# Two transformer layers: FFN, latent attention plus retention, FFN

A Trainium2 kernel in Tile, and a series of changes to it. Each change is traced through the code, then its result is given.

The kernel keeps the activations transposed in `xt`, eight slices of 128 features by 256 tokens, and streams packed weights in units through `emit_unit`, which loads `raw` by DMA and splits it into F32R `hi` and `lo` parts. `block` multiplies `hi` by both halves of a split activation and `lo` by the high half, accumulating in one 2 KiB PSUM bank whose two column halves `residual` adds to `x[d]`. Each layer runs a gated FFN of 22 blocks, a mixing stage with latent softmax attention and retention, and a second FFN; `prep` and `prep_sq` make the next stage's operands as each output slice finishes. PSUM holds two `mm2` tiles of two banks, two `aux` tiles and two `sS` tiles, eight banks in all. Tile derives the semaphores and slot releases from the tile accesses, and accumulating matmuls follow their program order on TensorE.

## The inputs

The reference program's inputs, by name, type and shape:

~~~text
x: float32 [1, 256, 1024]
positions: int32 [1, 256]
ffn1_norm: float32 [2, 1024]
ffn1_w_gate: float32 [2, 1024, 2816]
ffn1_w_up: float32 [2, 1024, 2816]
ffn1_w_down: float32 [2, 2816, 1024]
mix_norm: float32 [2, 1024]
w_in: float32 [2, 1024, 2464]
ret_head_norm: float32 [2, 4, 128]
q_lat_norm: float32 [2, 256]
w_uq: float32 [2, 256, 768]
kv_lat_norm: float32 [2, 128]
w_ukv: float32 [2, 128, 1024]
qn_nope: float32 [2, 64]
qn_rope: float32 [2, 32]
kn_nope: float32 [2, 64]
kn_rope: float32 [2, 32]
w_o: float32 [2, 1024, 1024]
ffn2_norm: float32 [2, 1024]
ffn2_w_gate: float32 [2, 1024, 2816]
ffn2_w_up: float32 [2, 1024, 2816]
ffn2_w_down: float32 [2, 2816, 1024]
~~~

## The kernel

This version passes the check below.

~~~python
import math
from contextlib import ExitStack
import numpy as np
import concourse.bacc as _bacc
import concourse.bass as bass
import concourse.tile as tile
from concourse import mybir
from concourse._compat import with_exitstack
from concourse.bass_utils import run_bass_kernel_spmd
from concourse.masks import make_identity
F32 = mybir.dt.float32
F32R = mybir.dt.float32r
I32 = mybir.dt.int32
AF = mybir.ActivationFunctionType
ALU = mybir.AluOpType
AX = mybir.AxisListType
P = 128
L = 2
D = 1024
KD = 8
S = 256
NT = 2
F = 2816
NF = 22
RH = 4
MH = 8
NOPE = 64
ROPE = 32
QK = NOPE + ROPE
EPS = 1e-6
SCALE = float(np.float32(QK) ** np.float32(-0.5))
NIF = 80
UW = 1024
RQ_SPLIT = [(0, 1, 2, 3), (4,), (5, 6, 7)]
RG_SPLIT = [(0, 1, 2, 3, 4), (5, 6, 7)]
C_MASK = 0
C_DEC = C_MASK + 384
C_INV = C_DEC + RH * 384
C_N3 = C_INV + NIF
C_N24 = C_N3 + 6
CW = C_N24 + 24
G_F1, G_MIX, G_F2, G_QL, G_KL, G_RH, G_QN, G_KN = 0, 8, 16, 24, 26, 27, 31, 32
GC = 33
GR = GC + 2 * ROPE
FFN_WIDTHS = [UW] * (2 * NF + NF)
WIDTHS = (FFN_WIDTHS + [2 * 416] * 4 + [UW] * 4 + [768] * 2 + [UW] + [UW] * 12 + [UW] * 8 + FFN_WIDTHS) * L
W_LAYER = sum(WIDTHS) // L
DN_ORDER = ([(d, k) for d in range(2) for k in range(NF - 2)] + [(d, k) for d in range(2) for k in (NF - 2, NF - 1)]
            + [(d, k) for d in range(2, KD) for k in range(NF)])
WO_ORDER = [(0, 0), (1, 0), (2, 0), (0, 1), (1, 1), (2, 1), (3, 0), (3, 1)]
def _short(v, bits):
    m, e = math.frexp(v)
    return math.ldexp(round(math.ldexp(m, bits)), e - bits)
@with_exitstack
def body(ctx: ExitStack, tc, xT_d, pos_d, cst_d, gn_d, w_d, out_d):
    nc = tc.nc
    const = ctx.enter_context(tc.tile_pool(name="const", bufs=1))
    wp = ctx.enter_context(tc.tile_pool(name="wp", bufs=3))
    xp = ctx.enter_context(tc.tile_pool(name="xp", bufs=1))
    hp = ctx.enter_context(tc.tile_pool(name="hp", bufs=1))
    tp = ctx.enter_context(tc.tile_pool(name="tp", bufs=2))
    ap = ctx.enter_context(tc.tile_pool(name="ap", bufs=1))
    sp = ctx.enter_context(tc.tile_pool(name="sp", bufs=2))
    mm2 = ctx.enter_context(tc.tile_pool(name="mm2", bufs=2, space=bass.MemoryType.PSUM))
    aux = ctx.enter_context(tc.tile_pool(name="aux", bufs=2, space=bass.MemoryType.PSUM))
    def ps2(name):
        return mm2.tile([P, 2, 512], F32, tag="mm2", name=name)
    def psS(name):
        return aux.tile([P, 512], F32, tag="sS", name=name)
    def ps1(name):
        return aux.tile([P, 512], F32, tag="aux", name=name)
    mm = nc.tensor.matmul
    tt = nc.vector.tensor_tensor
    stt = nc.vector.scalar_tensor_tensor
    ts = nc.vector.tensor_scalar
    act = nc.scalar.activation
    def split(h, lo, x, gain=None):
        if gain is None:
            act(out=h, in_=x, func=AF.Copy)
            tt(out=lo, in0=x, in1=h.bitcast(F32), op=ALU.subtract)
        else:
            act(out=h, in_=x, func=AF.Copy, scale=gain)
            stt(out=lo, in0=x, scalar=gain, in1=h.bitcast(F32), op0=ALU.mult, op1=ALU.subtract)
    units = []
    emitted = []
    off = [0]
    def add_unit(ncols, pieces=1, gains=None):
        units.append((off[0], ncols, pieces, gains))
        off[0] += ncols
        return len(units) - 1
    def emit_unit():
        o, n, pieces, gains = units[len(emitted)]
        i = len(emitted)
        assert n == WIDTHS[i]
        src = w_d[o * P:(o + n) * P].rearrange("(p c) -> p c", p=P)
        raw = wp.tile([P, UW], F32, tag="raw", name=f"raw{i}", bufs=4)
        hi = wp.tile([P, UW], F32R, tag="whi", name=f"whi{i}", bufs=7)
        lo = wp.tile([P, UW], F32R, tag="wlo", name=f"wlo{i}", bufs=7)
        step = n // pieces
        dstep = step if i < 4 else n
        for c in range(0, n, dstep):
            nc.sync.dma_start(out=raw[:, c:c + dstep], in_=src[:, c:c + dstep])
            if i == 0 and c == 0:
                nc.sync.dma_start(out=gn, in_=gn_d)
            if i < 2:
                xs = slice(UW * i + c, UW * i + c + dstep)
                nc.sync.dma_start(out=xt[:, xs], in_=xT_d[:, xs])
        segs = gains or [(c, step, None) for c in range(0, n, step)]
        for c, w, g in segs:
            split(hi[:, c:c + w], lo[:, c:c + w], raw[:, c:c + w], g)
        emitted.append((hi, lo))
    def get(i, ahead=2):
        while len(emitted) <= min(i + ahead, len(units) - 1):
            emit_unit()
        return emitted[i]
    xt = xp.tile([P, KD * S], F32, tag="x", name="x")
    x = [xt[:, d * S:(d + 1) * S] for d in range(KD)]
    gn = const.tile([P, L, GR], F32, name="gn")
    cst = const.tile([P, CW], F32, name="cst")
    posi = const.tile([P, NT], I32, name="posi")
    ident = const.tile([P, P], F32, name="ident")
    ones = const.tile([P, P], F32, name="ones")
    mhalf = const.tile([P, 8], F32, name="mhalf")
    plan = []
    for l in range(L):
        e = {}
        def ffn_units(first):
            gu = [add_unit(UW, 2 if first and f < 4 else 1) for f in range(2 * NF)]
            dn = [add_unit(UW) for _ in range(22)]
            return gu, dn
        e["f1"] = ffn_units(l == 0)
        e["ckq"] = [add_unit(2 * 416) for _ in range(4)]
        e["rq"] = [add_unit(UW) for _ in range(4)]
        gcol = lambda c: gn[:, l, c:c + 1]
        e["uq"] = [add_unit(768, 1, [(0, 768, gcol(G_QL + j))]) for j in range(2)]
        e["ukv"] = add_unit(1024, 1, [(0, 1024, gcol(G_KL))])
        for r in ("rg", "rk", "rv"):
            e[r] = [add_unit(UW) for _ in range(4)]
        hg = [(256 * j, 256, gcol(G_RH + j)) for j in range(RH)]
        e["wo"] = [add_unit(UW, 1, hg if half else None) for _, half in WO_ORDER]
        e["f2"] = ffn_units(False)
        plan.append(e)
    class Norm:
        pass
    def prep(d, st, gcol):
        xhl = hp.tile([P, 2, S], F32R, tag=f"xhl{d}", name=f"xhl{d}")
        split(xhl[:, 0], xhl[:, 1], x[d], gcol)
        st.xhl.append(xhl)
    def prep_sq(d, st, pool=False):
        sq = tp.tile([P, S], F32, tag="sq", name="sq", bufs=3)
        if pool:
            nc.gpsimd.tensor_tensor(out=sq, in0=x[d], in1=x[d], op=ALU.mult)
        else:
            act(out=sq, in_=x[d], func=AF.Square)
        if d == 0:
            st.acc = sq
        else:
            acc = tp.tile([P, S], F32, tag="acc", name="acc")
            (nc.gpsimd.tensor_tensor if pool else tt)(out=acc, in0=st.acc, in1=sq, op=ALU.add)
            st.acc = acc
    def new_norm():
        st = Norm()
        st.xhl = []
        return st
    def rsqrt(dst, src, k):
        if k <= 8:
            nc.gpsimd.tensor_tensor(out=dst, in0=src, in1=mhalf[:, :k], op=ALU.pow)
            return
        ts(out=dst.bitcast(I32), in0=src.bitcast(I32), scalar1=-0.5, scalar2=float(0x5F3759DF), op0=ALU.mult, op1=ALU.add)
        a = sp.tile([P, 48], F32, tag="nwa", name="nwa", bufs=1)[:, :k]
        b = sp.tile([P, 48], F32, tag="nwb", name="nwb", bufs=1)[:, :k]
        for _ in range(3):
            tt(out=a, in0=dst, in1=dst, op=ALU.mult)
            stt(out=b, in0=a, scalar=-0.5, in1=src, op0=ALU.mult, op1=ALU.mult)
            last = stt(out=dst, in0=b, scalar=1.5, in1=dst, op0=ALU.add, op1=ALU.mult)
        return last
    def rstd_of(st):
        ps = ps1("ss")
        for t in range(NT):
            tok = slice(t * P, (t + 1) * P)
            mm(out=ps[:, t:t + 1], lhsT=st.acc[:, tok], rhs=ones[:, 0:1], start=True, stop=True)
        ms = sp.tile([P, NT], F32, tag="ms", name="ms")
        ts(out=ms, in0=ps[:, :NT], scalar1=1.0 / D, scalar2=EPS, op0=ALU.mult, op1=ALU.add)
        st.ms = ms
    def rstd_rows(st):
        st.rstd = sp.tile([P, NT], F32, tag="rstd", name="rstd")
        rsqrt(st.rstd, st.ms, NT)
        st.dg = sp.tile([P, NT, P], F32, tag="dg", name="dg", bufs=1)
        for t in range(NT):
            ts(out=st.dg[:, t], in0=ident, scalar1=st.rstd[:, t:t + 1], scalar2=None, op0=ALU.mult)
    def rstd_bc(st):
        pb = ps1("rb")
        mm(out=pb[:, :S], lhsT=ones, rhs=st.dg.rearrange("p t c -> p (t c)"), start=True, stop=True)
        st.rbc = sp.tile([P, S], F32, tag="rbc", name="rbc", bufs=1)
        act(out=st.rbc, in_=pb[:, :S], func=AF.Copy)
    def block(ps, hi, lo, xhl, k, last):
        if k == 0:
            mm(out=ps, lhsT=hi, rhs=xhl.rearrange("p a s -> p (a s)"), start=True, stop=False)
            mm(out=ps[:, :S], lhsT=lo, rhs=xhl[:, 0], start=False, stop=False)
        else:
            mm(out=ps[:, :S], lhsT=lo, rhs=xhl[:, 0], start=False, stop=False)
            return mm(out=ps, lhsT=hi, rhs=xhl.rearrange("p a s -> p (a s)"), start=False, stop=last)
    def residual(d, ps, alpha):
        x1 = tp.tile([P, S], F32, tag="x1", name="x1")
        if alpha == 1.0:
            tt(out=x1, in0=ps[:, :S], in1=x[d], op=ALU.add)
            tt(out=x[d], in0=ps[:, S:], in1=x1, op=ALU.add)
        else:
            stt(out=x1, in0=ps[:, :S], scalar=alpha, in1=x[d], op0=ALU.mult, op1=ALU.add)
            stt(out=x[d], in0=ps[:, S:], scalar=alpha, in1=x1, op0=ALU.mult, op1=ALU.add)
    def ffn(st, gu, dn, nxt, gnext, first=False):
        h = []
        pgu = {}
        def gu_mm(f, ks=range(KD)):
            if f not in pgu:
                pgu[f] = ps2(f"gu{f}")
            ps = pgu[f]
            for k in ks:
                hi, lo = get(gu[2 * f + k // 4])
                for j in range(2):
                    c = slice((k % 4 * 2 + j) * P, (k % 4 * 2 + j + 1) * P)
                    m = block(ps[:, j], hi[:, c], lo[:, c], st.xhl[k], k, k == KD - 1)
            return m
        held = {}
        def gu_sum(f):
            ps = pgu.pop(f)
            a = tp.tile([P, 2, S], F32, tag="ga", name="ga")
            act(out=a, in_=ps[:, :, :S], func=AF.Copy)
            t = tp.tile([P, 2, S], F32, tag="gt", name="gt")
            tt(out=t, in0=ps[:, :, S:], in1=a, op=ALU.add)
            held[f] = t
        def gu_evict(f):
            if f not in held:
                gu_sum(f)
            t = held.pop(f)
            tt(out=t, in0=t, in1=st.rbc.unsqueeze(1).broadcast_to([P, 2, S]), op=ALU.mult)
            s = tp.tile([P, S], F32, tag="gs", name="gs")
            act(out=s, in_=t[:, 0], func=AF.Silu)
            hf = tp.tile([P, S], F32, tag="gh", name="gh")
            tt(out=hf, in0=s, in1=t[:, 1], op=ALU.mult)
            if f % 2 == 0:
                h.append(hp.tile([P, 2, 2, S], F32R, tag=f"h{f // 2}", name=f"h{f}"))
            hh = h[f // 2]
            split(hh[:, f % 2, 0], hh[:, f % 2, 1], hf)
        gu_mm(0)
        if first:
            m = gu_mm(1, range(6))
            with tc.issue_after(m.ins):
                rstd_of(st)
            rstd_rows(st)
            gu_mm(1, range(6, KD))
            gu_sum(0)
            m = gu_mm(2, range(3))
            with tc.issue_after(m.ins):
                rstd_bc(st)
            gu_evict(0)
            gu_evict(1)
            gu_mm(2, range(3, KD))
            gu_evict(2)
        else:
            rstd_of(st)
            rstd_rows(st)
            gu_mm(1, range(2))
            rstd_bc(st)
            gu_evict(0)
            gu_mm(1, range(2, KD))
            gu_evict(1)
        for f in range(3 if first else 2, NF):
            gu_mm(f)
            gu_evict(f)
        pss = {}
        for b, (d, k) in enumerate(DN_ORDER):
            if k == 0:
                pss[d] = (psS if d % 2 else ps1)(f"dn{d}")
            hi, lo = get(dn[b // 8])
            c = slice((b % 8) * P, (b % 8 + 1) * P)
            hk = h[k // 2][:, k % 2]
            if nxt is None and d == KD - 1:
                o = pss[d][:, :S]
                mm(out=o, lhsT=hi[:, c], rhs=hk[:, 0], start=(k == 0), stop=False)
                mm(out=o, lhsT=lo[:, c], rhs=hk[:, 0], start=False, stop=False)
                mm(out=o, lhsT=hi[:, c], rhs=hk[:, 1], start=False, stop=(k == NF - 1))
                if k == NF - 1:
                    stt(out=x[d], in0=o, scalar=0.5, in1=x[d], op0=ALU.mult, op1=ALU.add)
                    nc.sync.dma_start(out=out_d[d], in_=x[d])
                continue
            block(pss[d], hi[:, c], lo[:, c], hk, k, k == NF - 1)
            if k < NF - 1:
                continue
            residual(d, pss[d], 0.5)
            if nxt is not None:
                prep(d, nxt, gnext(d))
                prep_sq(d, nxt)
            else:
                nc.sync.dma_start(out=out_d[d], in_=x[d])
    def rope_tables():
        pf = const.tile([P, NT], F32, name="pf")
        nc.vector.tensor_copy(out=pf, in_=posi)
        two_pi = 2.0 * math.pi
        T1 = two_pi * 128.0
        a1 = _short(T1, 12)
        a2 = round((T1 - a1) * 2.0 ** 14) / 2.0 ** 14
        a3 = T1 - a1 - a2
        b1 = _short(two_pi, 12)
        b2 = two_pi - b1
        magic = 1.5 * 2.0 ** 23
        lim = 3.1415925
        cs = const.tile([P, 2, NT, NIF], F32, name="cs")
        ang = ap.tile([P, NT, NIF], F32, tag="rt0", name="ang")
        k1 = ap.tile([P, NT, NIF], F32, tag="rt1", name="k1")
        k2 = ap.tile([P, NT, NIF], F32, tag="rt2", name="k2")
        rr = ap.tile([P, 2, NT, NIF], F32, tag="rt3", name="rr")
        for t in range(NT):
            ts(out=ang[:, t], in0=cst[:, C_INV:C_INV + NIF], scalar1=pf[:, t:t + 1], scalar2=None, op0=ALU.mult)
        def rnd(k, src, period):
            ts(out=k, in0=src, scalar1=1.0 / period, scalar2=magic, op0=ALU.mult, op1=ALU.add)
            ts(out=k, in0=k, scalar1=magic, scalar2=None, op0=ALU.subtract)
        def sub(dst, k, c, src):
            stt(out=dst, in0=k, scalar=-c, in1=src, op0=ALU.mult, op1=ALU.add)
        rnd(k1, ang, T1)
        sub(ang, k1, a1, ang)
        sub(ang, k1, a2, ang)
        sub(k2, k1, a3, ang)
        rnd(k2, k2, two_pi)
        sub(ang, k2, b1, ang)
        sub(ang, k2, b2, ang)
        r = rr[:, 1]
        sub(r, k1, a3, ang)
        for edge, op, way in ((math.pi, ALU.is_gt, 1.0), (-math.pi, ALU.is_lt, -1.0)):
            ts(out=k1, in0=r, scalar1=edge, scalar2=None, op0=op)
            sub(r, k1, way * b1, r)
            sub(r, k1, way * b2, r)
        ts(out=r, in0=r, scalar1=lim, scalar2=-lim, op0=ALU.min, op1=ALU.max)
        stt(out=rr[:, 0], in0=r, scalar=-1.0, in1=r, op0=ALU.mult, op1=ALU.max)
        ts(out=rr[:, 0], in0=rr[:, 0], scalar1=-1.0, scalar2=math.pi / 2, op0=ALU.mult, op1=ALU.add)
        act(out=cs, in_=rr, func=AF.Sin)
        return cs
    def mix(l, st, e, cs, nxt, gnext):
        gcol = lambda c: gn[:, l, c:c + 1]
        def proj(us, width, ps, ks=range(KD), ahead=5):
            for k in ks:
                hi, lo = get(us[k // 2], ahead)
                c = slice((k % 2) * width, (k % 2 + 1) * width)
                for t in range(NT):
                    tok = slice(t * P, (t + 1) * P)
                    xh, xl = st.xhl[k][:, 0, tok], st.xhl[k][:, 1, tok]
                    o = ps[:, t, :width]
                    mm(out=o, lhsT=xh, rhs=hi[:, c], start=(k == 0), stop=False)
                    mm(out=o, lhsT=xh, rhs=lo[:, c], start=False, stop=False)
                    mm(out=o, lhsT=xl, rhs=hi[:, c], start=False, stop=(k == KD - 1))
            return ps
        pc = proj(e["ckq"], 416, ps2("ckq"))
        rstd_of(st)
        sv = sp.tile([P, 4, NT], F32, tag="sv", name="sv")
        ss = sp.tile([P, 3, NT], F32, tag="ss3", name="ss3")
        segs = ((0, 256), (256, 384), (384, 416))
        for t in range(NT):
            junk = tp.tile([P, 2 * S], F32, tag="ga", name="junk")
            for j, (a, b) in enumerate(segs):
                act(out=junk[:, a:b], in_=pc[:, t, a:b], func=AF.Square, accum_out=ss[:, j, t:t + 1])
        ts(out=sv[:, 0], in0=st.ms, scalar1=EPS, scalar2=None, op0=ALU.mult)
        tt(out=ss, in0=ss, in1=cst[:, C_N3:C_N3 + 6].rearrange("p (j t) -> p j t", t=NT), op=ALU.mult)
        tt(out=sv[:, 1:], in0=ss, in1=sv[:, 0:1].broadcast_to([P, 3, NT]), op=ALU.add)
        nc.vector.tensor_copy(out=sv[:, 0], in_=st.ms)
        rs = sp.tile([P, 4, NT], F32, tag="rs", name="rs")
        rsqrt(rs.rearrange("p j t -> p (j t)"), sv.rearrange("p j t -> p (j t)"), 8)
        rstd = rs[:, 0]
        ct = ap.tile([P, 3, NT, 64], F32, tag="ct", name="ct", bufs=1)
        for t in range(NT):
            r = rstd[:, t:t + 1]
            ts(out=ct[:, 0, t], in0=cs[:, 0, t, :64], scalar1=r, scalar2=None, op0=ALU.mult)
            ts(out=ct[:, 1, t], in0=cs[:, 1, t, :64], scalar1=r, scalar2=-1.0, op0=ALU.mult, op1=ALU.mult)
            ts(out=ct[:, 2, t], in0=cs[:, 1, t, :64], scalar1=r, scalar2=None, op0=ALU.mult)
        mq = ap.tile([P, NT, 4, 16], F32, tag="mq", name="mq", bufs=1)
        mk = ap.tile([P, NT, 4, 16], F32, tag="mk", name="mk", bufs=1)
        for m, go in ((mq, GC), (mk, GC + ROPE)):
            g1 = gn[:, l, go:go + 16].unsqueeze(1).broadcast_to([P, NT, 16])
            g2 = gn[:, l, go + 16:go + 32].unsqueeze(1).broadcast_to([P, NT, 16])
            cm, sm = cs[:, 0, :, 64:], cs[:, 1, :, 64:]
            gp = nc.gpsimd.tensor_tensor
            gp(out=m[:, :, 0], in0=cm, in1=g1, op=ALU.mult)
            gp(out=m[:, :, 1], in0=cm, in1=g2, op=ALU.mult)
            gp(out=m[:, :, 2], in0=sm, in1=g2, op=ALU.mult)
            gp(out=m[:, :, 3], in0=sm, in1=g1, op=ALU.mult)
        gqk = sp.tile([P, 1], F32, tag="gqk", name="gqk")
        nc.gpsimd.tensor_tensor(out=gqk, in0=gcol(G_QN), in1=gcol(G_KN), op=ALU.mult)
        def rot(dst, src, cosb, sinb, tmp, heads, n):
            sh = [P, heads, n]
            tt(out=tmp[:, :, 0], in0=src[:, :, 1], in1=sinb[0].broadcast_to(sh), op=ALU.mult)
            tt(out=tmp[:, :, 1], in0=src[:, :, 0], in1=sinb[1].broadcast_to(sh), op=ALU.mult)
            tt(out=dst[:, :, 0], in0=src[:, :, 0], in1=cosb[0].broadcast_to(sh), op=ALU.mult)
            tt(out=dst[:, :, 1], in0=src[:, :, 1], in1=cosb[1].broadcast_to(sh), op=ALU.mult)
            tt(out=dst[:, :, 0], in0=dst[:, :, 0], in1=tmp[:, :, 0], op=ALU.subtract)
            tt(out=dst[:, :, 1], in0=dst[:, :, 1], in1=tmp[:, :, 1], op=ALU.add)
        prq = ps2("rq")
        chl = []
        krt = []
        cns = []
        for t in range(NT):
            cn = tp.tile([P, 2 * S], F32, tag="gt", name="cn")
            for j, (a, b) in enumerate(segs):
                act(out=cn[:, a:b], in_=pc[:, t, a:b], func=AF.Copy, scale=rs[:, 1 + j, t:t + 1])
            cns.append(cn)
        for t in range(NT):
            proj(e["rq"], 512, prq, RQ_SPLIT[t], 3)
            cn = cns[t]
            pt = ps1("ctr")
            for j in range(3):
                nc.tensor.transpose(out=pt[:, j * P:(j + 1) * P], in_=cn[:, j * P:(j + 1) * P], identity=ident)
            ch = ap.tile([P, 2, 3, P], F32R, tag=f"chl{t}", name=f"chl{t}")
            split(ch[:, 0].rearrange("p j s -> p (j s)"), ch[:, 1].rearrange("p j s -> p (j s)"), pt[:, :384])
            chl.append(ch)
            kr = ap.tile([P, 1, 2, 16], F32, tag=f"kr{t}", name=f"kr{t}")
            kx = ap.tile([P, 1, 2, 16], F32, tag="kx", name="kx", bufs=2)
            m = mk[:, t]
            rot(kr, cn[:, 384:416].rearrange("p (o a b) -> p o a b", o=1, a=2),
                (m[:, 0:1], m[:, 1:2]), (m[:, 2:3], m[:, 3:4]), kx, 1, 16)
            krt.append(kr)
        def evict(ps, dst):
            for t in range(NT):
                act(out=dst[:, t], in_=ps[:, t], func=AF.Copy)
        def ret_rope(raw, tag, name):
            hv = raw.rearrange("p t (h a b) -> p t h a b", h=RH, a=2)
            x2 = hp.tile([P, NT, RH, 2, 64], F32, tag="h1", name="rx")
            for j in range(2):
                tt(out=x2[:, :, :, j], in0=hv[:, :, :, 1 - j],
                   in1=ct[:, 1 + j].unsqueeze(2).broadcast_to([P, NT, RH, 64]), op=ALU.mult)
            hf = raw.rearrange("p t (g b) -> p t g b", b=64)
            tt(out=hf, in0=hf, in1=ct[:, 0].unsqueeze(2).broadcast_to([P, NT, 2 * RH, 64]), op=ALU.mult)
            rf = raw.rearrange("p t c -> p (t c)")
            tt(out=rf, in0=rf, in1=x2.rearrange("p t h a b -> p (t h a b)"), op=ALU.add)
            out = hp.tile([P, RH, S], F32, tag=tag, name=name)
            for t in range(NT):
                pt = ps1("rtr")
                for h in range(RH):
                    nc.tensor.transpose(out=pt[:, h * P:(h + 1) * P], in_=raw[:, t, h * P:(h + 1) * P], identity=ident)
                act(out=out[:, :, t * P:(t + 1) * P], in_=pt.rearrange("p (h s) -> p h s", h=RH), func=AF.Copy)
            return out
        rqr = hp.tile([P, NT, 512], F32, tag="h8", name="rqr")
        proj(e["rq"], 512, prq, RQ_SPLIT[2], 3)
        evict(prq, rqr)
        qT = [hp.tile([P, 4, S], F32, tag=f"h{2 + i}", name=f"qT{i}") for i in range(2)]
        kT = [hp.tile([P, 4, S], F32, tag=f"h{4 + i}", name=f"kT{i}") for i in range(2)]
        vvt = hp.tile([P, NT, 512], F32, tag="h9", name="vv")
        vv = [vvt[:, t] for t in range(NT)]
        red = nc.vector.tensor_reduce
        qfs, kfs = [], []
        for t in range(NT):
            ch = chl[t]
            pq = ps2(f"q{t}")
            for half in range(2):
                o = pq[:, half, :384]
                for j in range(2):
                    hi, lo = get(e["uq"][j], 4)
                    c = slice(half * 384, half * 384 + 384)
                    mm(out=o, lhsT=ch[:, 0, j], rhs=hi[:, c], start=(j == 0), stop=False)
                    mm(out=o, lhsT=ch[:, 0, j], rhs=lo[:, c], start=False, stop=False)
                    mm(out=o, lhsT=ch[:, 1, j], rhs=hi[:, c], start=False, stop=(j == 1))
            hi, lo = get(e["ukv"], 4)
            pk = [ps1(f"k{t}"), ps1(f"v{t}")]
            for half in range(2):
                c = slice(half * 512, half * 512 + 512)
                mm(out=pk[half], lhsT=ch[:, 0, 2], rhs=hi[:, c], start=True, stop=False)
                mm(out=pk[half], lhsT=ch[:, 0, 2], rhs=lo[:, c], start=False, stop=False)
                mm(out=pk[half], lhsT=ch[:, 1, 2], rhs=hi[:, c], start=False, stop=True)
            qf = (hp if t else ap).tile([P, MH, QK], F32, tag="h7" if t else "qf", name="qf")
            act(out=qf.rearrange("p (a h) c -> p a (h c)", a=2), in_=pq[:, :, :384], func=AF.Copy)
            kf = (hp if t else ap).tile([P, MH, QK], F32, tag="h10" if t else "kf", name="kf")
            nc.vector.tensor_copy(out=kf[:, :, :NOPE], in_=pk[0].rearrange("p (h c) -> p h c", h=MH))
            act(out=vv[t], in_=pk[1], func=AF.Copy)
            act(out=kf[:, :, NOPE:], in_=krt[t].rearrange("p o a b -> p o (a b)").broadcast_to([P, MH, ROPE]), func=AF.Copy)
            qfs.append(qf)
            kfs.append(kf)
        prg = ps2("rg")
        get(e["rg"][3], 0)
        s24 = sp.tile([P, NT, 24], F32, tag="s24", name="s24")
        for t in range(NT):
            qf, kf = qfs[t], kfs[t]
            sqq = hp.tile([P, MH, QK], F32, tag="h1" if t else "h6", name="sqq")
            act(out=sqq, in_=qf, func=AF.Square)
            sqk = tp.tile([P, MH, NOPE], F32, tag="ga", name="sqk")
            act(out=sqk, in_=kf[:, :, :NOPE], func=AF.Square)
            red(out=s24[:, t, 0:8], in_=sqq[:, :, :NOPE], axis=AX.X, op=ALU.add)
            red(out=s24[:, t, 8:16], in_=sqq[:, :, NOPE:], axis=AX.X, op=ALU.add)
            red(out=s24[:, t, 16:24], in_=sqk, axis=AX.X, op=ALU.add)
        tt(out=s24, in0=s24, in1=cst[:, C_N24:C_N24 + 24].unsqueeze(1).broadcast_to([P, NT, 24]), op=ALU.mult)
        ts(out=s24, in0=s24, scalar1=EPS, scalar2=None, op0=ALU.add)
        r48 = sp.tile([P, NT, 24], F32, tag="r24", name="r24")
        newton = rsqrt(r48.rearrange("p t c -> p (t c)"), s24.rearrange("p t c -> p (t c)"), 48)
        for t in range(NT):
            qf, kf, r24 = qfs[t], kfs[t], r48[:, t]
            rb = lambda a, m: r24[:, a:a + MH].unsqueeze(2).broadcast_to([P, MH, m])
            tt(out=qf[:, :, :NOPE], in0=qf[:, :, :NOPE], in1=rb(0, NOPE), op=ALU.mult)
            qr = ap.tile([P, MH, 2, 16], F32, tag="qr", name="qr", bufs=1)
            tt(out=qr.rearrange("p h a b -> p h (a b)"), in0=qf[:, :, NOPE:], in1=rb(8, ROPE), op=ALU.mult)
            tt(out=kf[:, :, :NOPE], in0=kf[:, :, :NOPE], in1=rb(16, NOPE), op=ALU.mult)
            qx = ap.tile([P, MH, 2, 16], F32, tag="qx", name="qx", bufs=1)
            m = mq[:, t]
            rot(qf[:, :, NOPE:].rearrange("p h (a b) -> p h a b", a=2), qr,
                (m[:, 0:1], m[:, 1:2]), (m[:, 2:3], m[:, 3:4]), qx, MH, 16)
            proj(e["rg"], 512, prg, RG_SPLIT[t], 3 - RG_SPLIT[t][-1] // 2)
            for q4 in range(2):
                for src, dst, g in ((qf, qT, gqk[:QK]), (kf, kT, None)):
                    pt = ps1("qtr")
                    for h in range(4):
                        nc.tensor.transpose(out=pt[:QK, h * P:(h + 1) * P], in_=src[:, 4 * q4 + h], identity=ident)
                    o = dst[q4][:QK, :, t * P:(t + 1) * P]
                    i = pt[:QK].rearrange("p (h s) -> p h s", h=4)
                    if g is None:
                        act(out=o, in_=i, func=AF.Copy)
                    else:
                        act(out=o, in_=i, func=AF.Copy, scale=g)
        sg = [tp.tile([P, 512], F32, tag="gt", name="sg") for _ in range(NT)]
        for t in range(NT):
            act(out=sg[t], in_=prg[:, t], func=AF.Silu, scale=rstd[:, t:t + 1])
        with tc.issue_after(newton.ins):
            get(e["rk"][0], 2)
            rqT = ret_rope(rqr, "h0", "rqT")
        yhl = [None] * KD
        def head(h, po):
            ps = psS(f"s{h}")
            q, k = qT[h // 4][:QK, h % 4], kT[h // 4][:QK, h % 4]
            mm(out=ps[:, :P], lhsT=q[:, :P], rhs=k[:, :P], start=True, stop=True)
            mm(out=ps[:, P:384], lhsT=q[:, P:], rhs=k, start=True, stop=True)
            sm = ap.tile([P, 384], F32, tag="sm", name="sm", bufs=3)
            mx = sp.tile([P, 2], F32, tag="mx", name="mx", bufs=4)
            sums = sp.tile([P, 2], F32, tag="sums", name="sums", bufs=4)
            for t, (a, b) in enumerate(((0, P), (P, 384))):
                nc.vector.tensor_tensor_reduce(
                    out=sm[:, a:b], in0=ps[:, a:b], in1=cst[:, C_MASK + a:C_MASK + b], scale=-SCALE, scalar=3.0e38,
                    op0=ALU.add, op1=ALU.min, accum_out=mx[:, t:t + 1])
                act(out=sm[:, a:b], in_=sm[:, a:b], func=AF.Exp, bias=mx[:, t:t + 1],
                    scale=-1.0, accum_out=sums[:, t:t + 1])
            rc = sp.tile([P, 2], F32, tag="rc", name="rc", bufs=4)
            nc.vector.reciprocal(out=rc, in_=sums)
            for t, (a, b) in enumerate(((0, P), (P, 384))):
                act(out=sm[:, a:b], in_=sm[:, a:b], func=AF.Copy, scale=rc[:, t:t + 1])
            pp = ps1(f"pT{h}")
            for b in range(3):
                nc.tensor.transpose(out=pp[:, b * P:(b + 1) * P], in_=sm[:, b * P:(b + 1) * P], identity=ident)
            pT = ap.tile([P, 384], F32, tag="pT", name="pT", bufs=2)
            act(out=pT, in_=pp[:, :384], func=AF.Copy)
            r = slice(64 * (h % 2), 64 * (h % 2) + 64)
            c = slice(64 * h, 64 * h + 64)
            mm(out=po[r, :P], lhsT=vv[0][:, c], rhs=pT[:, :P], start=True, stop=True)
            mm(out=po[r, P:S], lhsT=vv[0][:, c], rhs=pT[:, P:S], start=True, stop=False)
            mm(out=po[r, P:S], lhsT=vv[1][:, c], rhs=pT[:, S:384], start=False, stop=True)
        rkr = hp.tile([P, NT, 512], F32, tag="h8", name="rkr")
        prk = ps2("rk")
        for h in range(MH):
            if h % 4 == 0:
                ym = hp.tile([P, 2, 2, S], F32R, tag=f"h{6 + h // 4}", name=f"ym{h // 4}")
            if h % 2 == 0:
                po = ps1(f"o{h // 2}")
            head(h, po)
            if h % 2 == 1:
                j = h % 4 // 2
                split(ym[:, j, 0], ym[:, j, 1], po[:, :S])
                yhl[RH + h // 2] = ym[:, j]
            if h < 4:
                proj(e["rk"], 512, prk, (2 * h, 2 * h + 1))
            if h == 3:
                evict(prk, rkr)
                prv = ps2("rv")
            if h == 4:
                rkT = ret_rope(rkr, "h1", "rkT")
                sd = []
                for r in range(RH):
                    ps = ps1(f"rs{r}")
                    mm(out=ps[:, :S], lhsT=rkT[:, r, :P], rhs=rqT[:, r], start=True, stop=True)
                    mm(out=ps[:, S:384], lhsT=rkT[:, r, P:], rhs=rqT[:, r, P:], start=True, stop=True)
                    sr = ap.tile([P, 384], F32, tag=f"sd{r}", name=f"sd{r}")
                    tt(out=sr, in0=ps[:, :384], in1=cst[:, C_DEC + 384 * r:C_DEC + 384 * (r + 1)], op=ALU.mult)
                    sd.append(sr)
            if h >= 4:
                proj(e["rv"], 512, prv, (2 * h - 8, 2 * h - 7))
        rv = hp.tile([P, NT, 512], F32, tag="h10", name="rv")
        for t in range(NT):
            ts(out=rv[:, t], in0=prv[:, t], scalar1=rstd[:, t:t + 1], scalar2=None, op0=ALU.mult)
        pss = {}
        def wo_unit(u):
            pr, half = WO_ORDER[u]
            if half == 0:
                if pr < 2:
                    pp = ps2(f"wo{pr}")
                    pss[pr] = [pp[:, 0], pp[:, 1]]
                else:
                    pss[pr] = [(psS if pr == 2 else ps1)(f"wo{pr}{i}") for i in range(2)]
            hi, lo = get(e["wo"][u])
            for ki in range(4):
                for i in range(2):
                    c = slice((2 * ki + i) * P, (2 * ki + i + 1) * P)
                    k = ki if half else 4 + ki
                    block(pss[pr][i], hi[:, c], lo[:, c], yhl[k], 4 * half + ki, half == 1 and ki == 3)
            if half:
                for i in range(2):
                    d = 2 * pr + i
                    residual(d, pss[pr][i], 1.0)
                    prep(d, nxt, gnext(d))
                    prep_sq(d, nxt)
        yr = [hp.tile([P, 2, 2, S], F32R, tag=f"h{i}", name=f"yr{i}") for i in range(2)]
        yn = hp.tile([P, NT, RH, P], F32, tag="h8", name="yn")
        pys = []
        for t in range(NT):
            py = ps1(f"ry{t}")
            for h in range(RH):
                c = slice(h * P, (h + 1) * P)
                if t == 0:
                    mm(out=py[:, c], lhsT=sd[h][:, :P], rhs=rv[:, 0, c], start=True, stop=True)
                else:
                    mm(out=py[:, c], lhsT=sd[h][:, P:S], rhs=rv[:, 0, c], start=True, stop=False)
                    mm(out=py[:, c], lhsT=sd[h][:, S:], rhs=rv[:, 1, c], start=False, stop=True)
            pys.append(py)
        for t in range(NT):
            py = pys[t]
            sq = tp.tile([P, RH, P], F32, tag="ga", name="ysq")
            act(out=sq.rearrange("p h e -> p (h e)"), in_=py, func=AF.Square)
            ss = sp.tile([P, RH], F32, tag="yss", name="yss")
            red(out=ss, in_=sq, axis=AX.X, op=ALU.add)
            ts(out=ss, in0=ss, scalar1=1.0 / P, scalar2=EPS, op0=ALU.mult, op1=ALU.add)
            ry = sp.tile([P, RH], F32, tag="yr", name="yr")
            rsqrt(ry, ss, RH)
            tt(out=yn[:, t].rearrange("p h e -> p (h e)"), in0=py, in1=sg[t], op=ALU.mult)
            tt(out=yn[:, t], in0=yn[:, t], in1=ry.unsqueeze(2).broadcast_to([P, RH, P]), op=ALU.mult)
        for u in range(2):
            wo_unit(u)
        for t in range(NT):
            pt = ps1("ytr")
            for h in range(RH):
                nc.tensor.transpose(out=pt[:, h * P:(h + 1) * P], in_=yn[:, t, h], identity=ident)
            tok = slice(t * P, (t + 1) * P)
            for i in range(2):
                split(yr[i][:, :, 0, tok], yr[i][:, :, 1, tok],
                      pt[:, i * S:(i + 1) * S].rearrange("p (h s) -> p h s", h=2))
        for h in range(RH):
            yhl[h] = yr[h // 2][:, h % 2]
        for u in range(2, 8):
            wo_unit(u)
    st = new_norm()
    nc.vector.memset(ones, 1.0)
    nc.gpsimd.memset(mhalf, -0.5)
    warm = const.tile([P, 1], F32, name="warm")
    act(out=warm, in_=ones[:, 0:1], func=AF.Silu)
    pw = ps1("warm")
    for _ in range(10):
        mm(out=pw[:, :P], lhsT=ones, rhs=ones, start=True, stop=True)
    get(0, 1)
    for d in range(KD):
        prep(d, st, gn[:, 0, G_F1 + d:G_F1 + d + 1])
    get(3, 0)
    for d in range(KD):
        prep_sq(d, st, True)
    make_identity(nc, ident)
    cs = None
    for l in range(L):
        e = plan[l]
        col = lambda base, ll=l: (lambda d: gn[:, ll, base + d:base + d + 1])
        n1 = new_norm()
        ffn(st, *e["f1"], n1, col(G_MIX), l == 0)
        if l == 0:
            nc.sync.dma_start(out=cst, in_=cst_d)
            nc.sync.dma_start(out=posi, in_=pos_d)
            cs = rope_tables()
        n2 = new_norm()
        mix(l, n1, e, cs, n2, col(G_F2))
        if l + 1 < L:
            st = new_norm()
            ffn(n2, *e["f2"], st, col(G_F1, l + 1))
        else:
            ffn(n2, *e["f2"], None, None)
def _consts():
    c = np.zeros((P, CW), np.float32)
    tri = np.where(np.arange(P)[:, None] >= np.arange(P)[None, :], 0.0, -1e30).astype(np.float32)
    c[:, C_MASK:C_MASK + P] = tri
    c[:, C_MASK + 2 * P:C_MASK + 3 * P] = tri
    lg = np.log(1.0 - 2.0 ** (-5.0 - np.arange(RH, dtype=np.float64)))
    m = np.arange(P)[:, None]
    cc = np.arange(S)[None, :]
    rel = cc - m
    for h in range(RH):
        dec = np.where(rel >= 0, np.exp(np.maximum(rel, 0) * lg[h]), 0.0) * P ** -0.5
        c[:, C_DEC + 384 * h:C_DEC + 384 * h + S] = dec
        c[:, C_DEC + 384 * h + S:C_DEC + 384 * (h + 1)] = dec[:, :P]
    o = C_INV
    for dim in (P, ROPE):
        e = np.arange(0, dim, 2, dtype=np.float32) / np.float32(dim)
        inv = np.float32(1.0) / (10000.0 ** e.astype(np.float64)).astype(np.float32)
        c[:, o:o + dim // 2] = inv
        o += dim // 2
    c[:, C_N3:C_N3 + 6] = np.repeat(np.array([1 / 256, 1 / 128, 1 / 32], np.float32), NT)
    c[:, C_N24:C_N24 + 24] = np.repeat(np.array([1 / 64, 1 / 32, 1 / 64], np.float32), 8)
    return c
def _pack_w(l, a):
    out = np.empty((P, W_LAYER), np.float32)
    o = 0
    def put(blk):
        nonlocal o
        n = blk.size // P
        out[:, o:o + n] = blk.reshape(P, n)
        o += n
    def ffn(p):
        g = a[p + "_w_gate"][l].reshape(KD, P, NF, P)
        u = a[p + "_w_up"][l].reshape(KD, P, NF, P)
        gu = np.stack([g, u], axis=3)
        put(gu.transpose(1, 2, 0, 3, 4))
        wd = a[p + "_w_down"][l].reshape(NF, P, KD, P)
        put(np.stack([wd[k, :, d] for d, k in DN_ORDER], axis=1))
    ffn("ffn1")
    w = a["w_in"][l].reshape(KD, P, -1)
    put(w[:, :, 2048:].transpose(1, 0, 2))
    put(w[:, :, :512].transpose(1, 0, 2))
    put(a["w_uq"][l].reshape(2, P, 768).transpose(1, 0, 2))
    kv = a["w_ukv"][l].reshape(P, MH, 2, 64)
    put(kv.transpose(0, 2, 1, 3))
    for j in (3, 1, 2):
        put(w[:, :, 512 * j:512 * (j + 1)].transpose(1, 0, 2))
    wo = a["w_o"][l].reshape(2, 4, P, 4, 2, P)
    for pr, half in WO_ORDER:
        put(wo[1 - half, :, :, pr].transpose(1, 0, 2, 3))
    ffn("ffn2")
    assert o == W_LAYER
    return out
def _pack_g(a):
    g = np.ones((P, L, GR), np.float32)
    for l in range(L):
        for name, c, k in (("ffn1_norm", G_F1, 8), ("mix_norm", G_MIX, 8), ("ffn2_norm", G_F2, 8),
                           ("q_lat_norm", G_QL, 2), ("kv_lat_norm", G_KL, 1), ("ret_head_norm", G_RH, 4)):
            g[:, l, c:c + k] = a[name][l].reshape(k, P).T
        g[:NOPE, l, G_QN] = a["qn_nope"][l]
        g[:NOPE, l, G_KN] = a["kn_nope"][l]
        g[:, l, GC:GC + ROPE] = a["qn_rope"][l][None]
        g[:, l, GC + ROPE:] = a["kn_rope"][l][None]
    return g
def kernel(**inputs):
    a = {k: np.asarray(v) for k, v in inputs.items()}
    xT = np.ascontiguousarray(a["x"].reshape(S, KD, P).transpose(2, 1, 0).reshape(P, KD * S))
    pos = np.ascontiguousarray(a["positions"].reshape(NT, P).T)
    cols = np.concatenate([_pack_w(l, a) for l in range(L)], axis=1)
    ends = np.cumsum(WIDTHS)
    w = np.concatenate([cols[:, e - n:e].ravel() for e, n in zip(ends, WIDTHS)])
    arrays = {"xT": xT, "pos": pos, "cst": _consts(), "gains": _pack_g(a), "w": w}
    nc = _bacc.Bacc("TRN2", target_bir_lowering=False, num_devices=1)
    aps = [nc.dram_tensor(k, v.shape, mybir.dt.from_np(v.dtype), kind="ExternalInput").ap()
           for k, v in arrays.items()]
    out = nc.dram_tensor("out_0_dram", (KD, P, S), F32, kind="ExternalOutput").ap()
    with tile.TileContext(nc) as tc:
        body(tc, *aps, out)
    nc.compile()
    r = run_bass_kernel_spmd(nc, [arrays], core_ids=[0])
    o = r.results[0]["out_0_dram"].reshape(D, S).T
    return np.ascontiguousarray(o).reshape(1, S, D)
~~~

## The check

Each version is built for the chip and then run in the instruction-level simulator with its race detector on. The run must end, and the outputs must be finite and agree with the reference within bounds. A version can fail by a data race (a PSUM bank conflict among them), a semaphore race, a deadlock, NaN or inf, wrong values, a read of memory that it has not written, or a refusal by the build. The simulator fills memory that was never written with NaN and refuses most reads of bytes that still belong to an earlier tile. Tile gives a tile its slot at its first write; tiles of one tag take their slots in the order in which the code first writes them, while other ready work may be reordered; a deadlock over slots is found when the kernel is built.

## Change 1, to the kernel above

~~~diff
--- before.py
+++ after.py
@@ -200,6 +200,25 @@
         else:
             mm(out=ps[:, :S], lhsT=lo, rhs=xhl[:, 0], start=False, stop=False)
             return mm(out=ps, lhsT=hi, rhs=xhl.rearrange("p a s -> p (a s)"), start=False, stop=last)
+    turn = [0]
+    def block_run(blocks):
+        new = [key for key, *_, first, last in blocks if first]
+        def his():
+            for key, ps, hi, lo, xhl, first, last in blocks:
+                mm(out=ps, lhsT=hi, rhs=xhl.rearrange("p a s -> p (a s)"), start=first, stop=last)
+        def los(which):
+            for key, ps, hi, lo, xhl, first, last in blocks:
+                if which(key in new):
+                    mm(out=ps[:, :S], lhsT=lo, rhs=xhl[:, 0], start=False, stop=False)
+        lo_before = turn[0] == 1 or any(last for *_, last in blocks)
+        if lo_before:
+            los(lambda first: not first)
+            his()
+            los(lambda first: first)
+        else:
+            his()
+            los(lambda first: True)
+        turn[0] = 0 if lo_before else 1
     def residual(d, ps, alpha):
         x1 = tp.tile([P, S], F32, tag="x1", name="x1")
         if alpha == 1.0:
@@ -215,12 +234,22 @@
             if f not in pgu:
                 pgu[f] = ps2(f"gu{f}")
             ps = pgu[f]
-            for k in ks:
-                hi, lo = get(gu[2 * f + k // 4])
-                for j in range(2):
-                    c = slice((k % 4 * 2 + j) * P, (k % 4 * 2 + j + 1) * P)
-                    m = block(ps[:, j], hi[:, c], lo[:, c], st.xhl[k], k, k == KD - 1)
-            return m
+            if first and f < 3:
+                for k in ks:
+                    hi, lo = get(gu[2 * f + k // 4])
+                    for j in range(2):
+                        c = slice((k % 4 * 2 + j) * P, (k % 4 * 2 + j + 1) * P)
+                        m = block(ps[:, j], hi[:, c], lo[:, c], st.xhl[k], k, k == KD - 1)
+                return m
+            for u in range(2):
+                sel = [k for k in ks if k // 4 == u]
+                if not sel:
+                    continue
+                hi, lo = get(gu[2 * f + u])
+                turn[0] = u
+                block_run([(j, ps[:, j], hi[:, (k % 4 * 2 + j) * P:(k % 4 * 2 + j + 1) * P],
+                            lo[:, (k % 4 * 2 + j) * P:(k % 4 * 2 + j + 1) * P], st.xhl[k], k == 0, k == KD - 1)
+                           for k in sel for j in range(2)])
         held = {}
         def gu_sum(f):
             ps = pgu.pop(f)
@@ -269,6 +298,20 @@
             gu_mm(f)
             gu_evict(f)
         pss = {}
+        turn[0] = 0
+        group = []
+        def flush(ds):
+            if group:
+                block_run(list(group))
+                group.clear()
+            for d in ds:
+                residual(d, pss[d], 0.5)
+                if nxt is not None:
+                    prep(d, nxt, gnext(d))
+                    prep_sq(d, nxt)
+                else:
+                    nc.sync.dma_start(out=out_d[d], in_=x[d])
+        done = []
         for b, (d, k) in enumerate(DN_ORDER):
             if k == 0:
                 pss[d] = (psS if d % 2 else ps1)(f"dn{d}")
@@ -587,11 +630,11 @@
                 else:
                     pss[pr] = [(psS if pr == 2 else ps1)(f"wo{pr}{i}") for i in range(2)]
             hi, lo = get(e["wo"][u])
-            for ki in range(4):
-                for i in range(2):
-                    c = slice((2 * ki + i) * P, (2 * ki + i + 1) * P)
-                    k = ki if half else 4 + ki
-                    block(pss[pr][i], hi[:, c], lo[:, c], yhl[k], 4 * half + ki, half == 1 and ki == 3)
+            if u == 0:
+                turn[0] = 0
+            block_run([(i, pss[pr][i], hi[:, (2 * ki + i) * P:(2 * ki + i + 1) * P],
+                        lo[:, (2 * ki + i) * P:(2 * ki + i + 1) * P], yhl[ki if half else 4 + ki],
+                        half == 0 and ki == 0, half == 1 and ki == 3) for ki in range(4) for i in range(2)])
             if half:
                 for i in range(2):
                     d = 2 * pr + i
~~~

The change adds `block_run`, which issues a unit's `hi` and `lo` matmuls in separate runs, uses it in `wo_unit` and in most `gu_mm` calls, and defines an uncalled `flush`. Two things are to be checked: whether each PSUM region's `start=True` matmul precedes and its `stop=True` matmul follows all its others in `block_run`, and whether every `gu_mm` call whose result supplies `m.ins` still returns an instruction.

With `lo_before` false, `block_run` issues `his()` and then every `lo`. With it true, it issues the `lo` of keys outside `new`, then `his()`, then the `lo` of keys in `new`. `gu_mm` sets `turn[0] = u`: unit 0 (k 0 to 3) has no `last`, so each j opens with its k = 0 `hi`; unit 1 (k 4 to 7) has an empty `new`, so all `lo` precede the `hi` run that ends at k = 7.

In `wo_unit`, units 0, 1, 2 and 6 start both keys and hold no `last`, so no `lo` precedes `his()` in either order. Units 3, 4, 5 and 7 hold `last`, which forces `lo_before` and ends them with `his()`. Every region has its own bank, so no start touches another sum, and each sum opens and closes correctly.

`m.ins` is taken from `gu_mm(1, range(6))` and `gu_mm(2, range(3))`, both under `if first:`. There `first and f < 3` selects `block`, whose calls at k = 5 and k = 2 return the `mm`. The down loop still calls `block`, and no line calls `flush`.

Verdict: it passes the check.

Result: the version passed the check.

## Change 2, on top of change 1

~~~diff
--- before.py
+++ after.py
@@ -234,22 +234,12 @@
             if f not in pgu:
                 pgu[f] = ps2(f"gu{f}")
             ps = pgu[f]
-            if first and f < 3:
-                for k in ks:
-                    hi, lo = get(gu[2 * f + k // 4])
-                    for j in range(2):
-                        c = slice((k % 4 * 2 + j) * P, (k % 4 * 2 + j + 1) * P)
-                        m = block(ps[:, j], hi[:, c], lo[:, c], st.xhl[k], k, k == KD - 1)
-                return m
-            for u in range(2):
-                sel = [k for k in ks if k // 4 == u]
-                if not sel:
-                    continue
-                hi, lo = get(gu[2 * f + u])
-                turn[0] = u
-                block_run([(j, ps[:, j], hi[:, (k % 4 * 2 + j) * P:(k % 4 * 2 + j + 1) * P],
-                            lo[:, (k % 4 * 2 + j) * P:(k % 4 * 2 + j + 1) * P], st.xhl[k], k == 0, k == KD - 1)
-                           for k in sel for j in range(2)])
+            for k in ks:
+                hi, lo = get(gu[2 * f + k // 4])
+                for j in range(2):
+                    c = slice((k % 4 * 2 + j) * P, (k % 4 * 2 + j + 1) * P)
+                    m = block(ps[:, j], hi[:, c], lo[:, c], st.xhl[k], k, k == KD - 1)
+            return m
         held = {}
         def gu_sum(f):
             ps = pgu.pop(f)
@@ -319,6 +309,9 @@
             c = slice((b % 8) * P, (b % 8 + 1) * P)
             hk = h[k // 2][:, k % 2]
             if nxt is None and d == KD - 1:
+                if group:
+                    flush(done)
+                    done = []
                 o = pss[d][:, :S]
                 mm(out=o, lhsT=hi[:, c], rhs=hk[:, 0], start=(k == 0), stop=False)
                 mm(out=o, lhsT=lo[:, c], rhs=hk[:, 0], start=False, stop=False)
@@ -327,15 +320,12 @@
                     stt(out=x[d], in0=o, scalar=0.5, in1=x[d], op0=ALU.mult, op1=ALU.add)
                     nc.sync.dma_start(out=out_d[d], in_=x[d])
                 continue
-            block(pss[d], hi[:, c], lo[:, c], hk, k, k == NF - 1)
-            if k < NF - 1:
-                continue
-            residual(d, pss[d], 0.5)
-            if nxt is not None:
-                prep(d, nxt, gnext(d))
-                prep_sq(d, nxt)
-            else:
-                nc.sync.dma_start(out=out_d[d], in_=x[d])
+            group.append((d, pss[d], hi[:, c], lo[:, c], hk, k == 0, k == NF - 1))
+            if k == NF - 1:
+                done.append(d)
+            if b % 8 == 7 or b == len(DN_ORDER) - 1:
+                flush(done)
+                done = []
     def rope_tables():
         pf = const.tile([P, NT], F32, name="pf")
         nc.vector.tensor_copy(out=pf, in_=posi)
~~~

The change restores `block` in `gu_mm` and collects the down projection into per-unit groups of up to eight blocks, which `flush` issues through `block_run` before the residuals. Two things are to be checked: whether a group that ends one `d` and starts the next keeps both accumulations ordered and within the `aux` and `sS` slots, and whether every group is flushed before the final `d == KD - 1` path proceeds.

`DN_ORDER` has 176 entries in 22 groups of eight, one per weight unit. Entries 40 to 47 end d = 0 and d = 1 and start d = 2; the groups at 64, 104, 128 and 152 each end one d and start the next. A `last` sets `lo_before`, so the old keys' `lo` run first, then `his()` with their stops and the new key's start, then the new key's `lo`. A key's first and last k never share a group, since eight is below 22.

`dn0` and `dn2` are live together in the two `aux` slots, `dn1` in `sS`. `ss` and `rb`, earlier in `aux`, are read by `rstd_of` and `rstd_bc`, which wait for no down matmul. `dn4` is first written at entry 88, after `residual(0)` and `residual(2)` are issued. From d = 2 on, neighbouring sums alternate between the two tags, so the slots suffice.

With `nxt is None`, d = 6 ends at entry 153, and 153 % 8 is 1, so two blocks are pending with `done` holding 6. At entry 154, `if group:` runs `flush(done)` before the first d = 7 matmul. `x[6]` is therefore updated and stored; otherwise entry 175 flushes.

Verdict: it passes the check.

Result: the version passed the check.

## Change 3, on top of change 1

~~~diff
--- before.py
+++ after.py
@@ -218,7 +218,7 @@
         else:
             his()
             los(lambda first: True)
-        turn[0] = 0 if lo_before else 1
+        turn[0] ^= 1
     def residual(d, ps, alpha):
         x1 = tp.tile([P, S], F32, tag="x1", name="x1")
         if alpha == 1.0:
@@ -319,6 +319,9 @@
             c = slice((b % 8) * P, (b % 8 + 1) * P)
             hk = h[k // 2][:, k % 2]
             if nxt is None and d == KD - 1:
+                if group:
+                    flush(done)
+                    done = []
                 o = pss[d][:, :S]
                 mm(out=o, lhsT=hi[:, c], rhs=hk[:, 0], start=(k == 0), stop=False)
                 mm(out=o, lhsT=lo[:, c], rhs=hk[:, 0], start=False, stop=False)
@@ -327,15 +330,12 @@
                     stt(out=x[d], in0=o, scalar=0.5, in1=x[d], op0=ALU.mult, op1=ALU.add)
                     nc.sync.dma_start(out=out_d[d], in_=x[d])
                 continue
-            block(pss[d], hi[:, c], lo[:, c], hk, k, k == NF - 1)
-            if k < NF - 1:
-                continue
-            residual(d, pss[d], 0.5)
-            if nxt is not None:
-                prep(d, nxt, gnext(d))
-                prep_sq(d, nxt)
-            else:
-                nc.sync.dma_start(out=out_d[d], in_=x[d])
+            group.append((d, pss[d], hi[:, c], lo[:, c], hk, k == 0, k == NF - 1))
+            if k == NF - 1:
+                done.append(d)
+            if b % 8 == 7 or b == len(DN_ORDER) - 1:
+                flush(done)
+                done = []
     def rope_tables():
         pf = const.tile([P, NT], F32, name="pf")
         nc.vector.tensor_copy(out=pf, in_=posi)
~~~

The change makes `block_run` toggle `turn[0]` after every run and routes the down projection through `group` and `flush`, one weight unit at a time. Two things are to be checked: whether either value of `turn[0]` leaves each accumulation opened by its `start=True` matmul and closed by its `stop=True` one, and whether each `residual` in `flush` follows all matmuls of its `pss[d]`.

`turn[0]` selects between two orders in `block_run`: `his()` and then every `lo`, or the `lo` of keys outside `new`, then `his()`, then the `lo` of keys in `new`. In both, a key in `new` gets its `hi` with `start=True` before any of its `lo`. `any(last for *_, last in blocks)` forces the second order, and no run both opens and closes a key, so a closing key's `lo` precede its stop whatever the toggle left. For example, the group at entries 88 to 95 starts d = 4 with `turn[0]` at 1: the first `lo` run is empty, `his()` starts the bank, and the `lo` follow. `gu_mm` sets `turn[0] = u` before each run. Both values keep every sum ordered.

A d enters `done` after its k = 21 block joins `group`. `flush` calls `block_run(list(group))` before `residual(d, pss[d], 0.5)`, which reads that same tile, so Tile orders the read behind the matmuls.

With `nxt is None`, entries 152 and 153 finish d = 6 and leave two blocks pending. `if group:` at entry 154 flushes them, so all of `x[6]` reaches `out_d[6]`.

Verdict: it passes the check.

Result: the version passed the check.
